# A change to a kernel

A Trainium2 kernel in Tile. Each change is traced through the code before it is run; then its result is given, and at the end why.

## The inputs

From the reference program:

~~~python
D_MODEL = 2048
BATCH = 1
SEQ = 512
DEPTH = 1
N_META = 16
ATTN_WIDTH = D_MODEL // 2
CONV_WIDTH = D_MODEL - ATTN_WIDTH
HEAD_DIM = 128
N_ATTN_HEADS = ATTN_WIDTH // HEAD_DIM
CONV_K = 3
D_FF = -(-(8 * D_MODEL) // (3 * 256)) * 256
Q_BLOCK = 128
IN_COLS = 3 * ATTN_WIDTH + 3 * CONV_WIDTH
EPS = 1e-6
kernel_name = "hymba_stickbreak_shortconv_swiglu"
_drawn_inputs = setup_inputs
def setup_inputs(seed: int = 0) -> dict:
    key = jax.random.key(seed)
    ks = jax.random.split(key, 16)
    f32 = jnp.float32
    def gain(k, shape):
        return 1.0 + 0.02 * jax.random.normal(k, shape, f32)
    return {
        "x": jax.random.normal(ks[0], (BATCH, SEQ, D_MODEL), f32),
        "meta_tokens": jax.random.normal(ks[1], (N_META, D_MODEL), f32),
        "g_mix": gain(ks[2], (DEPTH, D_MODEL)),
        "w_in": jax.random.normal(ks[3], (DEPTH, D_MODEL, IN_COLS), f32) * D_MODEL ** -0.5,
        "g_q": gain(ks[4], (DEPTH, HEAD_DIM)),
        "g_k": gain(ks[5], (DEPTH, HEAD_DIM)),
        "conv_w": jax.random.normal(ks[6], (DEPTH, CONV_K, CONV_WIDTH), f32) * CONV_K ** -0.5,
        "g_attn_out": gain(ks[7], (DEPTH, ATTN_WIDTH)),
        "g_conv_out": gain(ks[8], (DEPTH, CONV_WIDTH)),
        "w_out": jax.random.normal(ks[9], (DEPTH, D_MODEL, D_MODEL), f32) * D_MODEL ** -0.5,
        "g_ffn": gain(ks[10], (DEPTH, D_MODEL)),
        "w_gate": jax.random.normal(ks[11], (DEPTH, D_MODEL, D_FF), f32) * D_MODEL ** -0.5,
        "w_up": jax.random.normal(ks[12], (DEPTH, D_MODEL, D_FF), f32) * D_MODEL ** -0.5,
        "w_down": jax.random.normal(ks[13], (DEPTH, D_FF, D_MODEL), f32) * D_FF ** -0.5,
    }
def setup_inputs(seed=0):
    import zlib
    import numpy as np
    out = dict(_drawn_inputs(seed))
    spreads = {}
    factors = {'g_q': 8.0, 'g_k': 8.0, 'g_attn_out': 5.297, 'g_conv_out': 5.618, 'g_ffn': 5.113}
    for name, (base, spread) in spreads.items():
        noise = np.random.default_rng([zlib.crc32(name.encode()), seed]).standard_normal(out[name].shape)
        drawn = base * np.exp(spread * noise) if base else spread * noise
        out[name] = __import__('jax').numpy.asarray(drawn.astype(out[name].dtype))
    for name, factor in factors.items():
        out[name] = (out[name] * factor).astype(out[name].dtype)
    return out
~~~

## The kernel

This version passes the check below. Parts that the changes do not touch are left out, as marked.

~~~python
import math
from contextlib import ExitStack, nullcontext
import concourse.bass as bass
import concourse.tile as tile
from concourse import mybir
from concourse.masks import make_identity
from concourse._compat import with_exitstack
F32 = mybir.dt.float32
F32R = mybir.dt.float32r
AF = mybir.ActivationFunctionType
ALU = mybir.AluOpType
PSUM = bass.MemoryType.PSUM
P = 128
D = 2048
SEQ = 512
META = 16
L = META + SEQ
HEADS = 8
FF = 5632
KT = D // P
FT = FF // P
CHUNKS = (4, 6, 6, 6)
T2 = SEQ // 2
EPS = 1e-6
Q0 = [0, 112, 240, 368, 496]
@with_exitstack
def hybrid_layer(ctx: ExitStack, tc: tile.TileContext, xT, w_in, w_out, w_gu, w_down, vecs, out):
    nc = tc.nc
    ve, sc, gp, pe = nc.vector, nc.scalar, nc.gpsimd, nc.tensor
    def open_pool(name, bufs=1, **kw):
        return tc.alloc_tile_pool(name=name, bufs=bufs, reuse_waits="tile", **kw)
    keep = ctx.enter_context(tc.tile_pool(name="keep", bufs=1))
# ... lines 33 to 41 left out
    def t512(cols=SEQ, tag="t", bufs=6):
        n_tmp[0] += 1
        return tmp.tile([P, cols], F32, tag=tag, bufs=bufs, name=f"tmp{n_tmp[0]}")
    def small(name):
        return sm.tile([P, 512], F32, tag="sm", name=name)
    vec = keep.tile([P, 75], F32, name="vec")
# ... lines 48 to 53 left out
    ones = const.tile([P, P], F32, name="ones")
    ve.memset(ones, 1.0)
    one = const.tile([P, 1], F32, name="one")
# ... lines 57 to 60 left out
    ident = const.tile([P, P], F32, name="ident")
    make_identity(nc, ident)
    later = const.tile([P, P], F32, name="later")
# ... lines 64 to 67 left out
    carry = const.tile([P, P], F32R, name="carry")
    ve.tensor_copy(carry, later)
    ve.tensor_copy(carry[0:1, :], ones[0:1, :])
    ones_r = keep.tile([P, P], F32R, name="ones_r")
    ve.tensor_copy(ones_r, ones)
    later_r = const.tile([P, P], F32R, name="later_r")
    ve.tensor_copy(later_r, later)
    gq_s = const.tile([P, 1], F32, name="gq_s")
    ve.tensor_scalar(gq_s, g_q, 1.0 / math.sqrt(P), None, ALU.mult)
    acc_h = hpool.tile([P, SEQ], F32, name="acc_h")
    hpool.tile([P, 24], F32, name="pad_h")
    sw_in = sw.tile([P, 6 * 8 * P], F32, name="sw_in")
    sw_split = sw.tile([P, 6 * 8 * P], F32R, name="sw_split")
    def w_place(t, n, i):
        return t[:, i * n * P : (i + 1) * n * P]
    FIRST = ((0, 2), (2, 4), (4, 8), (8, 12), (12, 16))
    CB = 2
    OUT_TILES = [k + 8 * half for k in range(8) for half in (1, 0)]
# ... lines 86 to 95 left out
    CONV = len(pairs)
    def gate_up(f):
        return 8, [w_gu[n, f, k] for k in range(2) for n in range(2)]
    def two_down(j, n):
        return 2 * n, [
            w_down[4 * j + m : 4 * j + m + 3 : 2, k, :, : n * P].rearrange("t p c -> p t c") for k in range(2) for m in range(2)
        ]
# ... lines 103 to 111 left out
    QUADS = ("11", "12", "22", "21")
    SIX = CONV + FT + KT // 4
# ... lines 114 to 120 left out
    S_AHEAD = 2
    READ_FIRST = range(CONV + FT, SIX)
    latest, opened, put_off = [None], [None], []
    def load_first(i):
        _, a, b = pieces[i]
        at = w_place(sw_in, 8, 2 + (i + 1) % 2 * 2 + a // 8)
        raws.append(at[:, a % 8 * P : (a % 8 + b - a) * P])
        src = w_in[i % 2 * -8 + 8, a // 8][:, a % 8 * P : (a % 8 + b - a) * P]
        tc.keep_in_program_order(nc.sync.dma_start(raws[i], src))
    def quad_place(i, q):
        m = QUADS.index(q)
        return w_place(sw_in, pairs[i][0], m if i < SIX else (4 * (i - SIX) + m) % 6)
    def load_quad(i, q):
        if i < len(pairs):
            n, srcs = pairs[i]
            quads[i, q] = quad_place(i, q)
            src, dst = srcs[("11", "12", "21", "22").index(q)], quads[i, q]
            if len(src.shape) == 3:
                dst = dst.rearrange("p (t c) -> p t c", t=2)
            nc.sync.dma_start(dst, src)
    def load_wide(g, i):
        if i < len(groups_w[g]):
            wide[g, i] = w_place(sw_in, 8, i % 4)
            return nc.sync.dma_start(wide[g, i], groups_w[g][i])
        load_quad((0, CONV)[g], QUADS[i % 4])
    def load_next(i, q):
        m = QUADS.index(q)
        if i == CONV - 1:
            load_wide(1, m)
        elif i < SIX:
            load_quad(i + 1, q)
            if i + 1 == SIX and m == 3:
                load_quad(SIX + 1, QUADS[0])
        else:
            load_quad(i + 1 + (m + 2) // 4, QUADS[(m + 2) % 4])
    def split_quad(src, n, half=None, later=False):
        if half is None:
            at = (len(split_w) + 1) % (S_AHEAD + 1) * 16 * P
# ... lines 159 to 163 left out
        def low():
            latest[0] = ve.tensor_tensor(lo, src, hi.bitcast(F32), ALU.subtract)
# ... lines 166 to 169 left out
    def add_quads(i, name, a, b):
        n = pairs[i][0]
        sums[name] = w_place(sw_in, n, (4 if n == 8 else 6) + ((name == "t3") ^ i % 2))
        return ve.tensor_tensor(sums[name], a, b, ALU.add)
    def add_t3(i, b):
        t3 = add_quads(i, "t3", b["12"], b["22"])
        if i == CONV + 1:
            tc.keep_in_program_order(t3)
        load_next(i, "12")
    def add_last(i, b):
        ve.tensor_tensor(sums["t2"], sums["t2"], b["21"], ALU.add)
        load_next(i, "21")
    FIRST_ORDER = (5, 0, 1, 2, 3, 4, 6)
    def prepare():
        kind, i, s = pieces[len(split_w)]
        with tc.high_priority():
# ... lines 186 to 203 left out
                    def rest():
                        low()
                        if i - 1 == CONV:
                            add_quads(i, "t1", b["11"], b["12"])
                        load_next(i, "11")
# ... lines 209 to 232 left out
            elif s == 5:
                split_quad(b["21"], n)
                if not swapped:
                    add_last(i, b)
            else:
                if swapped:
                    with tc.issue_after(latest[0].ins):
                        add_last(i, b)
                split_quad(sums["t2"], n)
                if i + 1 == SIX:
                    load_quad(SIX + 1, QUADS[1])
    def next_w():
        ahead = max(min(n_first, used[0] + 6), used[0] + 1 + S_AHEAD)
        if used[0] < n_first:
            ahead = min(ahead, n_first + 1)
        while len(split_w) < min(len(pieces), ahead):
            if n_first < len(split_w) <= n_first + S_AHEAD:
                with tc.issue_after(read_q0[3].ins):
                    prepare()
            else:
                prepare()
        used[0] += 1
        return split_w[used[0] - 1]
    waiting = []
    def after(k_tiles, work):
        waiting.append([k_tiles, work])
    def tick():
        for w in waiting:
            w[0] -= 1
        while any(w[0] <= 0 for w in waiting):
            w = next(w for w in waiting if w[0] <= 0)
            waiting.remove(w)
            w[1]()
    def product_steps(parts, acts, n):
        k, last = 0, n - 1
        while k <= last:
            hi, lo = next_w()
            ws = [(hi[:, a : a + P], lo[:, a : a + P]) for a in range(0, hi.shape[-1], P)]
            for n_part, (ps, a, b) in enumerate(parts):
                for i, (wh, wl) in enumerate(ws):
                    ah, al = acts[k + i]
                    pe.matmul(ps, wh, ah[:, a:b], start=k + i == 0, stop=False)
                    for w, x in ((wl, ah), (wh, al)) if used[0] <= n_first else ((wh, al), (wl, ah)):
                        pe.matmul(ps, w, x[:, a:b], start=False, stop=k + i == last and x is (al if used[0] <= n_first else ah))
                    if (n_part * len(ws) + i + 1) % len(parts) == 0:
                        tick()
            k += len(ws)
            yield
    def product(parts, acts):
        for _ in product_steps(parts, acts, len(acts)):
            pass
    def split(hi, lo, src, eng=ve):
        return sc.copy(hi, src), eng.tensor_tensor(lo, src, hi.bitcast(F32), ALU.subtract)
    def rsqrt(dst, v, n, y=None, t=None, eng=ve, times=None):
        y = t512(n, "r", 3) if y is None else y
        t = t512(n, "r", 3) if t is None else t
        sc.activation(y[:, :n], v, AF.Ln)
        sc.activation(y[:, :n], y[:, :n], AF.Exp, scale=-0.5)
        last = sc.activation(t[:, :n], y[:, :n], AF.Square)
        if times is not None:
            eng.tensor_tensor(y[:, :n], y[:, :n], times, ALU.mult)
        eng.scalar_tensor_tensor(t[:, :n], t[:, :n], -0.5, v, ALU.mult, ALU.mult)
        eng.scalar_tensor_tensor(dst, t[:, :n], 1.5, y[:, :n], ALU.add, ALU.mult)
        return last
    def square_sum(acc, src, first, s=None, eng=gp):
        if first:
            sc.activation(acc, src, AF.Square)
        else:
            s = t512(src.shape[-1], "r", 3)[:, : src.shape[-1]] if s is None else s
            sc.activation(s, src, AF.Square)
            eng.tensor_tensor(acc, acc, s, ALU.add)
    dram = ctx.enter_context(tc.tile_pool(name="dram", bufs=1, space=bass.MemoryType.DRAM))
    accp = open_pool("accp")
    xpool = open_pool("xpool", KT, side="right")
    H = L // 2
    n_tiles = [npool.tile([P, 2, L + 48], F32R, name=f"n{k}")[:, :, 40:] for k in range(KT)]
    n_parts = [[t[:, part] for part in range(2)] for t in n_tiles]
    npool.tile([P, 52], F32, name="pad_n")
    n_hl = []
    accs = [rpool.tile([P, L], F32, name=f"acc_x{i}") for i in range(2)]
    acc = accs[0]
    ms, r, eps_r2, r2 = accs[1], rpool.tile([P, L], F32, name="r"), accs[1], acc
    def x_scale():
        ve.tensor_tensor(acc, acc, accs[1], ALU.add)
        for a in (0, H):
            ps = small(f"ssx{a}")
            pe.matmul(ps[:, :H], ones, acc[:, a : a + H], start=True, stop=True)
            ve.tensor_scalar(ms[:, a : a + H], ps[:, :H], 1.0 / D, EPS, ALU.mult, ALU.add)
        rsqrt(r, ms, L)
        gp.tensor_scalar(eps_r2, ms, EPS, 0.0, ALU.mult, ALU.add)
        gp.tensor_tensor(r2, r, r, ALU.mult)
    xts = []
    def load_x(k):
        xts.append(xpool.tile([P, L], F32, tag="xt", name=f"xt{k}"))
        nc.sync.dma_start(xts[k], xT[k])
    def split_x(k):
        nh, nl = (t[:, :L] for t in n_parts[k])
        g = g_mix[:, k : k + 1]
        sc.activation(nh, xts[k], AF.Copy, scale=g)
        ve.scalar_tensor_tensor(nl, xts[k], g, nh.bitcast(F32), ALU.mult, ALU.subtract)
        n_hl.append((nh, nl))
    def square_x(k):
        if k < 2:
            sc.activation(accs[k], xts[k], AF.Square)
        else:
            s = t512(L, "r", 3)
            sc.activation(s, xts[k], AF.Square)
            ve.tensor_tensor(accs[k % 2], accs[k % 2], s, ALU.add)
    def flat(ps):
        return ps.rearrange("p a b -> p (a b)")[:, T2 : T2 + L]
    def parts_of_all(ps):
        return [(ps[:, 0, T2:], 0, T2), (ps[:, 1, : L - T2], T2, L)]
    def two(t):
        return t.rearrange("p (a b) -> p a b", a=2)
    def read_qk(ps, g, cols):
        raw = t512(L, "e", 2)[:, :cols]
        s = t512(L, "e2", 2)[:, :cols]
        sc.activation(s, ps, AF.Square)
        last = sc.activation(raw, ps, AF.Copy, scale=g)
        return raw, s, cols, last
    pk0 = pp.tile([P, 2, 512], F32, tag="pp", name="pk0")
    pq0 = pp.tile([P, 2, 512], F32, tag="pp", name="pq0")
# ... lines 355 to 358 left out
    for a, b in FIRST:
# ... lines 360 to 363 left out
        for k in range(max(a, 1), b):
            load_x(k)
    with tc.high_priority(1 << 20):
        for i in range(2):
            tc.keep_in_program_order(load_wide(0, i))
    for a, b in FIRST:
        for k in range(a, b):
# ... lines 371 to 374 left out
    for k in range(6):
        square_x(k)
    with tc.issue_after(read_k0[3].ins):
        for k in range(6, KT):
            square_x(k)
    after(16, x_scale)
    xpool.release()
    apool = open_pool("apool", side="right")
    kns = [apool.tile([P, 640], F32, name=f"kn{i}") for i in range(1)]
    for t in kns:
        gp.memset(t[:, L:640], 0.0)
    for tag, n in (("kh", 384), ("kl", 384), ("sh", L), ("sl", L), ("qn", SEQ), ("qh", SEQ), ("ql", SEQ), ("bh", 288), ("bl", 288), ("sp", 1344)):
        apool.tile([P, n], F32 if tag in ("qn", "sp") else F32R, tag=tag, name=f"first_{tag}")
    accp.tile([P, 48], F32, name="pad_acc")
    acc_c = accp.tile([P, SEQ], F32, name="acc_c")
    acc_a = accp.tile([P, SEQ], F32, name="acc_a")
    stpool = open_pool("stpool")
    N = T2 + 2
    C0 = META - 2
    mix_dram = dram.tile([P, 4, 8, 2 * N], F32R, name="mix_dram")
    MIX_AT = (1, 2, 0, 3)
    xpool2 = open_pool("xpool2")
    oa_dram = [dram.tile([P, 2, SEQ], F32R, name=f"oa_dram{h}") for h in range(HEADS)]
    def stage(name):
        return stpool.tile([P, 4 * N], F32R, tag="st_o", bufs=2, name=name)
    xs = {}
    def load_mix(k):
        xs[k] = xpool2.tile([P, 4, N], F32, tag="x", name=f"x_mix{k}")
        for m in range(4):
            at = C0 + m % 2 * T2
            tc.keep_in_program_order(nc.sync.dma_start(xs[k][:, m], xT[k + m // 2 * 8][:, at : at + N]))
    def mix_x(k):
        x = xs[k]
        for i in range(2):
            sc.activation(x[:, 2 * i : 2 * i + 2], x[:, 2 * i : 2 * i + 2], AF.Copy, scale=g_mix[:, k + 8 * i : k + 8 * i + 1])
        a0, a1, b0, b1 = (x[:, m] for m in range(4))
        ve.tensor_tensor(b1, b1, a1, ALU.subtract)
        ve.tensor_tensor(a1, a0, a1, ALU.subtract)
        ve.scalar_tensor_tensor(a0, b1, -1.0, a0, ALU.mult, ALU.subtract)
        ve.scalar_tensor_tensor(b0, a0, -1.0, b0, ALU.mult, ALU.subtract)
        for m in (2, 0):
            st = stage(f"st_x{k}_{m}").rearrange("p (a b n) -> p a b n", a=2, b=2)
            split(st[:, :, 0], st[:, :, 1], x[:, m : m + 2])
            gp.dma_start(mix_dram[:, 2 - m : 4 - m, k], st.rearrange("p a b n -> p a (b n)"))
    def qk_norm(read, dst, parts_of, name):
        raw, s, cols = read[:3]
        sh = apool.tile([P, L], F32R, tag="sh", name=f"sh_{name}")[:, :cols]
        sl = apool.tile([P, L], F32R, tag="sl", name=f"sl_{name}")[:, :cols]
        cuts = [(0, cols)] if cols == SEQ else [(0, T2), (T2, L)]
        split(sh, sl, s)
        def finish():
            v = t512(L, "v", 2)[:, :cols]
            for a, b in cuts:
                q = small(f"ss_{name}{a}")[:, : b - a]
                pe.matmul(q, ones_r, sh[:, a:b], start=True, stop=False)
                pe.matmul(q, ones_r, sl[:, a:b], start=False, stop=True)
                ve.scalar_tensor_tensor(
                    v[:, a:b], q, 1.0 / P, eps_r2[:, L - cols + a : L - cols + b], ALU.mult, ALU.add
                )
            rsqrt(dst, v, cols, times=raw)
            hi, lo, n = parts_of
            split(hi, lo, dst[:, :n])
        return finish
    SEG = [(0, 512), (512, 912), (912, 1344)]
    def head(h):
        if h:
            pk = pp.tile([P, 2, 512], F32, tag="pp", name=f"pk{h}")
            product(parts_of_all(pk), n_hl)
        read = read_qk(flat(pk), g_k, L) if h else read_k0
        kn = kns[0]
        kh = apool.tile([P, 384], F32R, tag="kh", name=f"kh{h}")
        kl = apool.tile([P, 384], F32R, tag="kl", name=f"kl{h}")
        after(8 if h else 19, qk_norm(read, kn[:, :L], (kh, kl, 384), f"k{h}"))
        if h:
            load_mix(h - 1)
            pq = pp.tile([P, 2, 512], F32, tag="pp", name=f"pq{h}")
            product([(pq[:, 0, :], META, L)], n_hl)
        read = read_qk(pq[:, 0, :], gq_s, SEQ) if h else read_q0
        qn = apool.tile([P, SEQ], F32, tag="qn", name=f"qn{h}")
        qh = apool.tile([P, SEQ], F32R, tag="qh", name=f"qh{h}")
        ql = apool.tile([P, SEQ], F32R, tag="ql", name=f"ql{h}")
        after(9 if h else 22, qk_norm(read, qn, (qh, ql, SEQ), f"q{h}"))
        pv = pp.tile([P, 2, 512], F32, tag="pp", name=f"pv{h}")
        product(parts_of_all(pv), n_hl)
        vt = t512(L, "e", 2)
        with tc.high_priority(0 if h else 1 << 20):
            ve.tensor_tensor(vt[:, :L], flat(pv), r, ALU.mult)
        after(6 if h else 15, lambda: attend(h, kn, kh, kl, qn, qh, ql, vt))
    def attend(h, kn, kh, kl, qn, qh, ql, vt):
        ta, tb = small(f"va{h}"), small(f"vb{h}")
        for b in range(4):
            pe.transpose(ta[:, b * P : (b + 1) * P], vt[:, b * P : (b + 1) * P], ident)
        pe.transpose(tb[:16, :P], vt[:, 512:L], ident)
        vh = apool.tile([P, 384], F32R, tag="vh", name=f"vh{h}")
        vl = apool.tile([P, 384], F32R, tag="vl", name=f"vl{h}")
        v32 = apool.tile([P, 256], F32, tag="v32", name=f"v32{h}")
        split(vh, vl, ta[:, :384])
        ve.tensor_copy(v32[:, :P], ta[:, 384:512])
        ve.tensor_copy(v32[:16, P:], tb[:16, :P])
        zs = {}
        for b in (2, 1, 0):
            zs[b] = z = small(f"z{h}_{b}")
            kk, q0 = slice(b * P, (b + 1) * P), Q0[b]
            n = SEQ - q0
            pe.matmul(z[:, :n], kh[:, kk], qh[:, q0:], start=True, stop=False)
            pe.matmul(z[:, :n], kh[:, kk], ql[:, q0:], start=False, stop=False)
            pe.matmul(z[:, :n], kl[:, kk], qh[:, q0:], start=False, stop=True)
            if b == 2:
                pe.matmul(z[:, 272:416], kn[:, 384:512], qn[:, 368:], start=True, stop=True)
                pe.matmul(z[:, 416:432], kn[:, 512:640], qn[:, 496:], start=True, stop=True)
        lw = apool.tile([P, 1344], F32, tag="lw", name=f"lw{h}")
        sp = apool.tile([P, 1344], F32, tag="sp", name=f"sp{h}")
        lb = apool.tile([P, 1344], F32, tag="lb", name=f"lb{h}")
        def causal(t, s):
            regions = {0: [(0, 112, 16)], 1: [(0, P, 0)], 2: [(0, P, 0), (272, 400, 0), (416, 432, 0)]}
            for a, b, base in regions[s]:
                v = t[:, SEG[s][0] + a : SEG[s][0] + b]
                gp.affine_select(
                    out=v, in_=v, pattern=[[1, b - a]], compare_op=ALU.is_gt, fill=0.0,
                    base=base, channel_multiplier=-1,
                )
        hl, ws = [None] * 3, [None] * 3
        for s in (2, 1, 0):
            a, b = SEG[s]
            z = zs[s][:, : b - a]
            sc.activation(lw[:, a:b], z, AF.Abs)
            sc.activation(lw[:, a:b], lw[:, a:b], AF.Exp, scale=-1.0)
            sc.activation(lw[:, a:b], lw[:, a:b], AF.Ln, bias=one[:, 0:1])
            ve.scalar_tensor_tensor(sp[:, a:b], z, 0.0, lw[:, a:b], ALU.max, ALU.add)
            ve.scalar_tensor_tensor(lb[:, a:b], z, 0.0, lw[:, a:b], ALU.min, ALU.subtract)
            causal(sp, s)
            th = apool.tile([P, b - a], F32R, tag=f"th{s}", name=f"sph{h}_{s}")
            tl = apool.tile([P, b - a], F32R, tag=f"tl{s}", name=f"spl{h}_{s}")
            split(th, tl, sp[:, a:b])
            hl[s] = (th, tl)
            if s == 2:
                late = lw[:, a : a + 288]
                ve.tensor_copy(late[:, :P], sp[:, 1184:1312])
                ve.tensor_tensor(late[:, P:144], sp[:, 1312:1328], sp[:, 1328:1344], ALU.add)
                gp.memset(late[:, 144:272], 0.0)
                ve.tensor_copy(late[:, 272:], sp[:, 1328:1344])
                bh = apool.tile([P, 288], F32R, tag="bh", name=f"bh{h}")
                bl = apool.tile([P, 288], F32R, tag="bl", name=f"bl{h}")
                split(bh, bl, late)
            else:
                gp.memset(lw[0:1, a : a + Q0[s + 1] - Q0[s]], 0.0)
        def sums(s):
            a, b = SEG[s]
            th, tl = hl[s]
            c = small(f"c{h}_{s}")
            if s == 2:
                pe.matmul(c[:, :432], later_r, th, start=True, stop=False)
                pe.matmul(c[:, :432], later_r, tl, start=False, stop=False)
                pe.matmul(c[:, P:416], ones_r, bh, start=False, stop=False)
                pe.matmul(c[:, P:416], ones_r, bl, start=False, stop=True)
            else:
                pe.matmul(c[:, : b - a], carry, th, start=True, stop=False)
                pe.matmul(c[:, : b - a], carry, tl, start=False, stop=True)
            if s:
                n, (a0, b0) = SEQ - Q0[s], SEG[s - 1]
                th, tl = hl[s - 1]
                ve.tensor_tensor(lw[0:1, b0 - n : b0], c[0:1, :n], sp[0:1, a : a + n], ALU.add)
                split(th[0:1, :], tl[0:1, :], lw[0:1, a0:b0])
                after(6, lambda: sums(s - 1))
            ve.tensor_tensor(lb[:, a:b], lb[:, a:b], c[:, : b - a], ALU.subtract)
            sc.activation(lw[:, a:b], lb[:, a:b], AF.Exp)
            causal(lw, s)
            n = (512, 400, 272)[s]
            th = apool.tile([P, b - a], F32R, tag=f"th{s}", name=f"wh{h}_{s}")
            tl = apool.tile([P, b - a], F32R, tag=f"tl{s}", name=f"wl{h}_{s}")
            split(th[:, :n], tl[:, :n], lw[:, a : a + n])
            ws[s] = (th[:, :n], tl[:, :n])
            if s == 0:
                after(11, lambda: mix(ws))
        def mix(ws):
            o = small(f"o{h}")
# ... lines 551 to 558 left out
            g = g_att[:, h : h + 1]
            st = stage(f"st_o{h}")[:, : 2 * SEQ].rearrange("p (a b) -> p a b", a=2)
            hi = sc.activation(st[:, 0], o, AF.Copy, scale=g)
            lo = ve.scalar_tensor_tensor(st[:, 1], o, g, st[:, 0].bitcast(F32), ALU.mult, ALU.subtract)
            square_sum(acc_a, o, h == 0, eng=ve)
            gp.dma_start(oa_dram[h], st)
            if h < HEADS - 1:
                with tc.issue_after(hi.ins), tc.issue_after(lo.ins):
                    mix_x(h)
        after(14, lambda: sums(2))
    for h in range(HEADS):
        head(h)
    def token_scale(acc, dst, count, name, work, eng=ve, in_order=False):
        sh, sl, v, y, t = work
        with tc.high_priority(1 << 20 if in_order else 0):
            split(sh, sl, acc, eng)
            ps = small(f"ss_{name}")
            first_sum = pe.matmul(ps, ones_r, sh, start=True, stop=False)
            if in_order:
                tc.keep_in_program_order(first_sum)
            pe.matmul(ps, ones_r, sl, start=False, stop=True)
        ve.tensor_scalar(v, ps, 1.0 / count, EPS, ALU.mult, ALU.add)
        return rsqrt(dst, v, SEQ, y, t, eng)
    def cu_product(name):
        ps = pp.tile([P, 2, 512], F32, tag="pp", name=name)
        product([(ps[:, t, :N], C0 + t * T2, C0 + t * T2 + N) for t in range(2)], n_hl)
        return ps
    def conv3(y, cu, j):
        sc.activation(y, cu[:, :SEQ], AF.Copy, scale=cw[:, 3 * j : 3 * j + 1])
        for t in (1, 2):
            ve.scalar_tensor_tensor(y, cu[:, t : t + SEQ], cw[:, 3 * j + t : 3 * j + t + 1], y, ALU.mult, ALU.add)
    def gated(p, j, y, gb, s):
        ve.tensor_tensor(p, y, gb, ALU.mult)
        square_sum(acc_c, p, j == 0, s, ve)
        sc.activation(p, p, AF.Copy, scale=g_cnv[:, j : j + 1])
    load_mix(7)
    after(19, lambda: mix_x(7))
    pc = cu_product("pc0")
    cu0 = t512(L, "e", 2)[:, : SEQ + 2]
    ve.tensor_tensor(cu0[:, :T2], pc[:, 0, :T2], r2[:, C0 : C0 + T2], ALU.mult)
    ve.tensor_tensor(cu0[:, T2:], pc[:, 1, :N], r2[:, C0 + T2 :], ALU.mult)
    pu = cu_product("pu0")
    ve.tensor_tensor(cu0[:, :T2], pu[:, 0, :T2], cu0[:, :T2], ALU.mult)
    ve.tensor_tensor(cu0[:, T2:], pu[:, 1, :N], cu0[:, T2:], ALU.mult)
    y0 = t512(L, "e2", 2)[:, :SEQ]
    conv3(y0, cu0, 0)
    pb = pp.tile([P, 2, 512], F32, tag="pp", name="pb0")
    product([(pb[:, 0, :], META, L)], n_hl)
    gb0 = t512(L, "v", 2)[:, :SEQ]
    ve.tensor_tensor(gb0, pb[:, 0, :], r[:, META:], ALU.mult)
    assert not waiting
    apool.release()
    xpool2.release()
    stpool.release()
    ocpool = open_pool("ocpool")
    def oc_slot(i, dt, name):
        return ocpool.tile([P, SEQ], dt, tag=f"oc{i}", name=name)
    OC_ORDER = (0, 1, 2, 3, 4, 5, 7, 6)
    ocf = {0: oc_slot(0, F32, "p0")}
    gated(ocf[0], 0, y0, gb0, t512(L, "r", 3)[:, :SEQ])
    tmp.release()
    const.release()
    mixp = open_pool("mixp")
    mixed = [[mixp.tile([P, 4, 2, N], F32R, name=f"mixed{i}_{m}") for m in range(2)] for i in (1, 2, 3)]
    for i, t in enumerate(mixed):
        for m in range(2):
            with tc.high_priority(1 << 20):
                load = gp.dma_start(t[m].rearrange("p k a n -> p k (a n)"), mix_dram[:, MIX_AT[i], 4 * m : 4 * m + 4])
                if i or m:
                    tc.keep_in_program_order(load)
    ctmp = open_pool("ctmp", side="right")
    def raw_block(kh, th, a=0, n=N):
        at = C0 + th * T2 + a
        return lambda part, k: n_parts[k + 8 * kh][part][:, at : at + n]
    def mixed_block(t, a=0, n=N):
        return lambda part, k: t[k // 4][:, k % 4, part, a : a + n]
    def last_block(a=0, n=N):
        return lambda part, k: n_parts[k][part][:, C0 + N + a : C0 + N + a + n]
    def conv_acts(a=0, n=N):
        return [
            raw_block(0, 0, a, n),
            *(mixed_block(t, a, n) for t in mixed),
            last_block(a, n),
            raw_block(1, 0, a, n),
            raw_block(1, 1, a, n),
        ]
    CN = SEQ + 2
    gb1 = oc_slot(7, F32, "gb1")
    pb = pp.tile([P, 2, 512], F32, tag="pp", name="pb1")
    product([(pb[:, 0, :], META, L)], n_hl)
    ve.tensor_tensor(gb1, pb[:, 0, :], r[:, META:], ALU.mult)
    sm.release()
    pp.release()
    xyz = open_pool("xyz", 2, space=PSUM)
    sm = open_pool("sm2", 1, space=PSUM)
    for k in range(8):
        tc.keep_in_program_order(gp.dma_start(n_tiles[k][:, :, C0 + N : C0 + 2 * N], mix_dram[:, MIX_AT[3], k].rearrange("p (a n) -> p a n", a=2)))
    sides_c = ctmp.tile([P, 3, N], F32, name="sides_c")
    def wide_product(parts, acts):
        hi, lo = next_w()
        for ps, a, b in parts:
            for n, (k, ah, al) in enumerate(acts):
                kk = slice(k * P, (k + 1) * P)
                pe.matmul(ps, hi[:, kk], ah[:, a:b], start=n == 0, stop=False)
                pe.matmul(ps, hi[:, kk], al[:, a:b], start=False, stop=False)
                pe.matmul(ps, lo[:, kk], ah[:, a:b], start=False, stop=n == 7)
                if b == SEQ:
                    tick()
    def block_product(ps, act, start):
        hi, lo = next_w()
        i = pieces[used[0] - 1][1]
        m = max(1, ps.shape[-1] // T2)
        cols = ps.shape[-1] // m
        n = pairs[i][0] // m
        for j in range(m):
            p, skip = ps[:, j * cols : (j + 1) * cols], m > 1 or not start
            for k in range(n):
                kk = slice((j * n + k) * P, (j * n + k + 1) * P)
                ah, al = act(0, k), act(1, k)
                opening = pe.matmul(p, hi[:, kk], ah, start=start and j == k == 0, stop=False, skip_group_check=skip)
                if j == k == 0:
                    tc.keep_in_program_order(opening)
                pe.matmul(p, hi[:, kk], al, start=False, stop=False, skip_group_check=skip)
                pe.matmul(p, lo[:, kk], ah, start=False, stop=k == n - 1, skip_group_check=skip)
    between = []
    def go_between():
        if between:
            with tc.high_priority(), tc.issue_after(latest[0].ins):
                between.pop(0)()
    def pair_product(acts, cols, out2, side, fifth=None):
        i = pieces[used[0]][1]
        def bank(name):
            return xyz.tile([P, 512], F32, tag=name, name=f"{name}{i}")[:, :cols]
        def read_out(dst, src):
            with tc.high_priority(1 << 20 if i in (CONV, CONV + 1) else 0):
                sc.copy(dst, src)
        y, z, x = bank("y"), bank("z"), bank("x")
        p1, p5, u2 = side
# ... lines 697 to 712 left out
        while put_off:
            with tc.high_priority(), tc.issue_after(opened[0].ins):
                put_off.pop()()
        if fifth:
            fifth()
        if not first:
            block_product(y, acts[5], True)
        return y, lambda: (block_product(x, acts[6], False), x)[1]
    def conv_pair(j):
        u = ctmp.tile([P, CN], F32, tag="cu", bufs=2, name=f"cu{j}")
        y, last = pair_product(conv_acts(), N, [u[:, t * T2 : t * T2 + N] for t in range(2)], [sides_c[:, t] for t in range(3)])
        ve.tensor_tensor(u, u, r2[:, C0:], ALU.mult)
        c = sides_c[:, 0, :T2]
        ve.tensor_tensor(c, y[:, :T2], c, ALU.add)
        ve.tensor_tensor(u[:, :T2], u[:, :T2], c, ALU.mult)
        x = last()
        ve.tensor_tensor(u[:, T2:], x, u[:, T2:], ALU.mult)
        ocf[j] = ctmp.tile([P, SEQ], F32, tag="work0", name="y6") if j == 6 else oc_slot(min(j, 6), F32, f"y{j}")
        conv3(ocf[j], u, j)
    def gate_pair(j):
        b1 = ctmp.tile([P, CN], F32, tag="cu", bufs=2, name=f"b{j}")[:, :SEQ]
        b0 = ctmp.tile([P, CN], F32, name=f"b{j - 1}", tag="b0")[:, :SEQ]
        y, last = pair_product(conv_acts(2, T2), T2, [b1[:, t * T2 : (t + 1) * T2] for t in range(2)], [sides_c[:, t, :T2] for t in range(3)])
        ve.tensor_tensor(b1, b1, r[:, META:], ALU.mult)
        gated(ocf[j], j, ocf[j], b1, b1)
        c = sides_c[:, 0, :T2]
        ve.tensor_tensor(c, y, c, ALU.add)
        ve.tensor_tensor(b0[:, :T2], c, r[:, META : META + T2], ALU.mult)
        x = last()
        ve.tensor_tensor(b0[:, T2:], x, r[:, META + T2 :], ALU.mult)
        gated(ocf[j - 1], j - 1, ocf[j - 1], b0, b0)
    def scale_a():
        w = [ctmp.tile([P, SEQ], F32, tag=f"work{i}", name=f"work_a{i}") for i in range(3)]
        token_scale(acc_a, acc_a, 1024, "a", (oc_slot(6, F32R, "acc_hi"), oc_slot(7, F32R, "acc_lo"), *w))
    for j in range(1, HEADS):
        conv_pair(j)
        if j == 1:
            gated(ocf[1], 1, ocf[1], gb1, gb1)
        elif j == 2:
            scale_a()
        elif j % 2:
            gate_pair(j)
    mixp.release()
    oapool = open_pool("oapool")
    oa_all = [oapool.tile([P, 4, 2, SEQ], F32R, name=f"oa{i}") for i in range(2)]
    for h in range(HEADS):
        gp.dma_start(oa_all[h // 4][:, h % 4], oa_dram[h])
    oc_hi = oapool.tile([P, HEADS, SEQ], F32R, name="oc_hi")
    oc_lo = {}
    for j, i in zip(OC_ORDER, (7, 0, 1, 2, 3, 4, 5, 6)):
        oc_lo[j] = oc_slot(i, F32R, f"oc_lo{j}")
        split(oc_hi[:, j], oc_lo[j], ocf[j])
    ctmp.release()
    rpool.release()
    npool.release()
    oa = [(h, oa_all[h // 4][:, h % 4, 0], oa_all[h // 4][:, h % 4, 1]) for h in range(HEADS)]
    oc = [(j, oc_hi[:, j], oc_lo[j]) for j in OC_ORDER]
    fpool = open_pool("fpool", side="right")
    hbuf = open_pool("hbuf", side="right")
    def slots(pool, dt, m, n, name, **kw):
        c = 2 * m * n * T2
        t = pool.tile([P, c + 64], dt, name=name, **kw)
        t = t[:, 4 : 4 + c].rearrange("p (s a k t) -> p s a k t", s=m, a=2, k=n)
        return [t[:, s] for s in range(m)]
    def slot(pool, dt, n, tag, name):
        return slots(pool, dt, 1, n, name, tag=tag)[0]
    def pad(pool, n):
        pool.tile([P, n // 4], F32, name=f"pad_{pool.name}")
# ... lines 781 to 784 left out
    fx = {i: dram.tile([P, 2, 8, T2], F32R, name=f"fx{i}") for i in (4, 6)}
    def wide_tmp(tag, dt=F32, bufs=1):
        n_tmp[0] += 1
        return hbuf.tile([P, SEQ], dt, tag=tag, bufs=bufs, name=f"w{n_tmp[0]}")
    def scale_c():
        w = (wide_tmp("st", F32R, 2), wide_tmp("st", F32R, 2), t2, wide_tmp("h", bufs=2), t1)
        token_scale(acc_c, acc_c, 1024, "c", w)
    t1, t2 = (w_place(sw_in, 8, 5)[:, n * SEQ : (n + 1) * SEQ] for n in range(2))
    def load_f(s, n):
        for part in range(2):
            gp.dma_start(acts[s][:, part, :n], fx[s][:, part, :n], max_dma_last_dim=4096)
    ps_out = []
    def out_tile():
        i = len(ps_out)
        ps_out.append([[(xyz.tile([P, 512], F32, tag=t, name=f"po{i}{t}"), 0, SEQ)] for t in ("x", "z")])
        if i == KT - 1:
            z, y = ps_out[i][1][0][0], xyz.tile([P, 512], F32, tag="y", name=f"po{i}y")
            ps_out[i][1] = [(y[:, T2:], T2, SEQ), (z[:, :T2], 0, T2)]
    after(3, scale_c)
    for _ in range(2):
        out_tile()
    for part in range(2):
        for i in range(2):
            wide_product(ps_out[i][part], (oa, oc)[part])
    for i, j in enumerate(OUT_TILES):
        hj = wide_tmp("h", bufs=2)
        gp.dma_start(hj, xT[j][:, META:])
        if 0 < i < KT - 1:
            out_tile()
            for part in range(2):
                wide_product(ps_out[i + 1][part], (oa, oc)[part])
        if i == KT - 2:
            oapool.release()
            ocpool.release()
            fp = open_pool("fp")
            pad(fp, 64)
            sides = fp.tile([P, 3 * T2], F32, name="sides")
            rings_p = {0: open_pool("ring_0")}
            pad(rings_p[0], 32)
            rings, n_ring, ring = {}, [6], {}
            groups = {0: (0, 1), 1: (1, 2), 3: (1, 1), 4: (1, 1), 5: (1, 1), 6: (2, 1), 7: (2, 5)}
            def new_places(i):
                p, m = groups[i]
                for n, t in enumerate(slots(rings_p[p], F32R, m, 6, f"ring{i}", tag=f"ring{i}")):
                    ring[i + n] = t
            def ring_place():
                n_ring[0] += 1
                return ring[(n_ring[0] - 1) % 12]
            new_places(0)
            fpool_last = open_pool("fpool_last")
            for s in (4, 6):
                acts[s] = slot(fpool_last, F32R, 8, f"f{s}", f"f{s}")
            with tc.high_priority(1 << 20):
                load_f(4, 7)
        ps = ps_out[i]
        half, k = divmod(j, 8)
        if half == 1:
            src = hbuf.tile([P, 6, T2], F32, tag="src", name=f"src{k}")
        def residual(eng):
            ve.tensor_tensor(t1, ps[0][0][0], acc_a, ALU.mult)
            eng.tensor_tensor(hj, hj, t1, ALU.add)
            for o, a, b in ps[1]:
                ve.tensor_tensor(t2[:, a:b], o, acc_c[:, a:b], ALU.mult)
                eng.tensor_tensor(hj[:, a:b], hj[:, a:b], t2[:, a:b], ALU.add)
                blks = src[:, 2 * half + a // T2 : 2 * half + b // T2]
                sc.activation(blks, hj[:, a:b].rearrange("p (a t) -> p a t", t=T2), AF.Copy, scale=g_ffn[:, j : j + 1])
                if a:
                    late_block()
        def split_f(s, i):
            split(acts[s][:, 0, k], acts[s][:, 1, k], src[:, i])
        def late_block():
            ve.tensor_tensor(src[:, 4], src[:, 3], src[:, 1], ALU.subtract)
            split_f(1, 4)
        def third_block():
            ve.scalar_tensor_tensor(src[:, 4], src[:, 4], -1.0, src[:, 0], ALU.mult, ALU.subtract)
            split_f(2, 4)
        def fourth_block():
            ve.scalar_tensor_tensor(src[:, 5], src[:, 4], -1.0, src[:, 2], ALU.mult, ALU.subtract)
            if i < KT - 1:
                ve.tensor_tensor(src[:, 1], src[:, 0], src[:, 1], ALU.subtract)
            split_f(3, 5)
        def fifth_block():
            ve.tensor_tensor(src[:, 1], src[:, 0], src[:, 1], ALU.subtract)
            split_f(4, 1)
            square_sum(acc_h, hj, False, wide_tmp("h", bufs=2), ve)
            hbuf.release()
            nonlocal apool
            apool = open_pool("apool")
        if i == KT - 1:
            with tc.high_priority(1 << 20):
                residual(ve)
                split_f(0, 0)
            between.extend([third_block, fourth_block, fifth_block])
        else:
            residual(gp if half else ve)
            if half:
                split_f(5, 2)
            else:
# ... lines 883 to 885 left out
                fourth_block()
            st = two(wide_tmp("st", F32R, 2))
            split(st[:, 0], st[:, 1], src[:, 3 if half else 1])
            gp.dma_start(fx[6 if half else 4][:, :, k], st)
            if i == KT - 2:
                with tc.high_priority(1 << 20):
                    load_f(6, 8)
        if i < KT - 1:
            square_sum(acc_h, hj, i == 0, t1)
        (gp if i < KT - 1 else nc.sync).dma_start(out[j], hj)
    assert not waiting
    acts = [acts[s] for s in range(7)]
    def ffn_pair(acts, c1, c2, fifth=None):
        cols = c1.shape[-1]
        side = [sides[:, n * T2 : n * T2 + cols] if cols == T2 or not n else c2[:, 2 - n] for n in range(3)]
        views = [lambda part, k, t=t: t[:, part, k] for t in acts]
        y, last = pair_product(views, cols, [c2[:, t] for t in range(2)], side, fifth)
        ve.tensor_tensor(c1[:, 0], y, side[0], ALU.add)
        return last()
    gu_pool = open_pool("gu_pool", 2)
    def h_scale():
        w = apool.tile([P, 5, SEQ], F32R, tag="s5", name="work_r")
        a, b = apool.tile([P, 2, SEQ], F32, tag="odd", name="work_a"), apool.tile([P, SEQ], F32, tag="even", name="work_b")
        last = token_scale(acc_h, acc_h, D, "h", (w[:, 0], w[:, 1], a[:, 0], a[:, 1], b), ve, True)
        with tc.issue_after(last.ins):
            sc.preload_act_table_set("silu_and_others")
    r_h = two(acc_h)
    fd = [[dram.tile([P, 2, n, T2], F32R, name=f"fd{c}_{s}") for s in range(7)] for c, n in enumerate(CHUNKS)]
    at = [(c, k) for c, n in enumerate(CHUNKS) for k in range(n)]
    def store_acts(blks, n, slots, kp):
        t = apool.tile([P, 2, n, T2], F32R, tag=f"s{n}", name=f"s{kp}_{n}")
        split(t[:, 0], t[:, 1], blks)
        c, k = at[kp]
        for i, s in enumerate(slots):
            if kp < FT // 2 - 1:
                gp.dma_start(fd[c][s][:, :, k], t[:, :, i])
            else:
                nc.sync.dma_start(fd[c][s][:, :, k].bitcast(F32), t[:, :, i].bitcast(F32))
    even = [None]
    def gate(f, g1, u1, x):
        if f < 2 * CHUNKS[0]:
# ... lines 927 to 930 left out
        if f % 2 == 0:
            even[0] = even_f = apool.tile([P, 3, T2], F32, tag="even", name=f"even{f}")
# ... lines 933 to 935 left out
        else:
            even_f = even[0]
            odd = apool.tile([P, 5, T2], F32, tag="odd", name=f"odd{f}")
# ... lines 939 to 943 left out
    def load_acts(c, s):
        if c < len(CHUNKS):
            n = CHUNKS[c]
            if c:
                rings[c, s] = ring_place()[:, :, :n]
            elif s:
                rings[c, s] = slot(first, F32R, n, f"first{s}", f"first{s}")
            else:
                rings[c, s] = ring[0][:, :, :n]
            for part in range(2):
                gp.dma_start(rings[c, s][:, part], fd[c][s][:, part], max_dma_last_dim=3072)
    for f in range(FT):
        g1 = gu_pool.tile([P, 2, T2], F32, tag="c1", name=f"g{f}")
        u1 = gu_pool.tile([P, 2, T2], F32, tag="c2", name=f"u{f}")
        x = ffn_pair(acts, g1, u1, None if f else h_scale)
        if f < FT - 1:
            gate(f, g1, u1, x)
        if f == 2 * CHUNKS[0] + 1:
            load_acts(0, 0)
    fpool.release()
    first = open_pool("ring_first", side="right")
    with tc.high_priority(1 << 20):
        for s in range(1, 7):
            load_acts(0, s)
    d_first = first.tile([P, 4, SEQ], F32, name="d_first")
    pad(first, 11936 - 8192)
    gate(FT - 1, g1, u1, x)
    apool.release()
    gu_pool.release()
    fpool_last.release()
    cpool = open_pool("cpool")
    d = cpool.tile([P, 4, SEQ], F32, name="d")
# ... lines 976 to 978 left out
    def add_down(j, c):
        gp.dma_start(two(out[j]), c, accum_op=ALU.add)
    def part(c, n):
        return c[:, :, n * T2 : (n + 1) * T2]
# ... lines 983 to 1038 left out
def kernel(**inputs):
# ... lines 1040 to 1042 left out
    def a(name):
        return np.asarray(inputs[name])
    def tiles(w, rows):
        k, n = w.shape
        t = w.reshape(k // rows, rows // P, P, n // P, P).transpose(3, 0, 2, 1, 4)
        return np.ascontiguousarray(t).reshape(n // P, k // rows, P, rows)
    def cols(v):
        return v.reshape(-1, P).T
    xT = np.concatenate([a("meta_tokens"), a("x")[0]], axis=0).T
# ... lines 1052 to 1075 left out
    args = [nc.dram_tensor(n, v.shape, mybir.dt.from_np(v.dtype), kind="ExternalInput").ap() for n, v in arrays.items()]
    out = nc.dram_tensor("out_T", (KT, P, SEQ), F32, kind="ExternalOutput").ap()
# ... lines 1078 to 1083 left out
~~~

## The check

Each version is built for the chip and then run in the instruction-level simulator with its race detector on. The run must end, and the outputs must be finite and agree with the reference within bounds. A version can fail by a data race, a semaphore race, a deadlock, NaN or inf, wrong values, a read of memory that it has not written, or a refusal by the build. The simulator fills memory that was never written with NaN and refuses most reads of bytes that still belong to an earlier tile. Tile gives a tile its slot at its first write; tiles of one tag take their slots in the order in which the code first writes them, while other ready work may be reordered; a deadlock over slots is found when the kernel is built. The race detector takes semaphore waits and drains, with what follows from them, as order. Queue order serves between TensorE's matmuls and transposes, except in the row-tile case below; on another engine it does not order a compute instruction's write after an earlier compute instruction's read, whatever the distance. It also counts as data races, when nothing orders them, two engines on one PSUM bank and 32-partition quadrant, reads included; two matmuls from different row tiles of one tiling mode into one bank and quadrant; and two Pool instructions in which different Q7 cores both read or both write the same 16 partitions, the cores being counted from each operand's start partition. A wait on an engine's compute instruction covers its earlier compute instructions. Most reads of SBUF or PSUM bytes last written under another tensor's name are refused, padding included.

## Change 1, to the kernel above

~~~diff
--- before.py
+++ after.py
@@ -383,15 +383,24 @@
     kns = [apool.tile([P, 640], F32, name=f"kn{i}") for i in range(1)]
     for t in kns:
         gp.memset(t[:, L:640], 0.0)
-    for tag, n in (("kh", 384), ("kl", 384), ("sh", L), ("sl", L), ("qn", SEQ), ("qh", SEQ), ("ql", SEQ), ("bh", 288), ("bl", 288), ("sp", 1344)):
-        apool.tile([P, n], F32 if tag in ("qn", "sp") else F32R, tag=tag, name=f"first_{tag}")
+    apool.tile([P, 1344], F32, tag="sp", name="first_sp")
     accp.tile([P, 48], F32, name="pad_acc")
     acc_c = accp.tile([P, SEQ], F32, name="acc_c")
     acc_a = accp.tile([P, SEQ], F32, name="acc_a")
-    stpool = open_pool("stpool")
     N = T2 + 2
     C0 = META - 2
-    mix_dram = dram.tile([P, 4, 8, 2 * N], F32R, name="mix_dram")
+    mpool = open_pool("mpool")
+    def host(m, name):
+        return mpool.tile([P, 8 * N + (48 if m == 0 else 0)], F32R, tag=f"m{m}", name=name)
+    hosts = [host(m, f"host{m}") for m in range(2)]
+    lent = {}
+    for t, row in zip(hosts, ((("kh", 384), ("kl", 384), ("sh", L), ("sl", L)), (("qh", SEQ), ("ql", SEQ), ("bh", 288), ("bl", 288)))):
+        at = 0
+        for tag, n in row:
+            lent[tag] = t[:, at : at + n]
+            at += n
+    stpool = open_pool("stpool")
+    mix_dram = [dram.tile([P, 4, 4, 2 * N], F32R, name=f"mix_dram{m}") for m in range(2)]
     MIX_AT = (1, 2, 0, 3)
     xpool2 = open_pool("xpool2")
     oa_dram = [dram.tile([P, 2, SEQ], F32R, name=f"oa_dram{h}") for h in range(HEADS)]
@@ -415,11 +424,11 @@
         for m in (2, 0):
             st = stage(f"st_x{k}_{m}").rearrange("p (a b n) -> p a b n", a=2, b=2)
             split(st[:, :, 0], st[:, :, 1], x[:, m : m + 2])
-            gp.dma_start(mix_dram[:, 2 - m : 4 - m, k], st.rearrange("p a b n -> p a (b n)"))
+            gp.dma_start(mix_dram[k // 4][:, 2 - m : 4 - m, k % 4], st.rearrange("p a b n -> p a (b n)"))
     def qk_norm(read, dst, parts_of, name):
         raw, s, cols = read[:3]
-        sh = apool.tile([P, L], F32R, tag="sh", name=f"sh_{name}")[:, :cols]
-        sl = apool.tile([P, L], F32R, tag="sl", name=f"sl_{name}")[:, :cols]
+        sh, sl = (lent[t][:, :cols] for t in ("sh", "sl"))
+        dst = raw if dst is None else dst
         cuts = [(0, cols)] if cols == SEQ else [(0, T2), (T2, L)]
         split(sh, sl, s)
         def finish():
@@ -435,6 +444,7 @@
             hi, lo, n = parts_of
             split(hi, lo, dst[:, :n])
         return finish
+    selected = [None]
     SEG = [(0, 512), (512, 912), (912, 1344)]
     def head(h):
         if h:
@@ -442,18 +452,15 @@
             product(parts_of_all(pk), n_hl)
         read = read_qk(flat(pk), g_k, L) if h else read_k0
         kn = kns[0]
-        kh = apool.tile([P, 384], F32R, tag="kh", name=f"kh{h}")
-        kl = apool.tile([P, 384], F32R, tag="kl", name=f"kl{h}")
+        kh, kl = lent["kh"], lent["kl"]
         after(8 if h else 19, qk_norm(read, kn[:, :L], (kh, kl, 384), f"k{h}"))
         if h:
             load_mix(h - 1)
             pq = pp.tile([P, 2, 512], F32, tag="pp", name=f"pq{h}")
             product([(pq[:, 0, :], META, L)], n_hl)
         read = read_qk(pq[:, 0, :], gq_s, SEQ) if h else read_q0
-        qn = apool.tile([P, SEQ], F32, tag="qn", name=f"qn{h}")
-        qh = apool.tile([P, SEQ], F32R, tag="qh", name=f"qh{h}")
-        ql = apool.tile([P, SEQ], F32R, tag="ql", name=f"ql{h}")
-        after(9 if h else 22, qk_norm(read, qn, (qh, ql, SEQ), f"q{h}"))
+        qn, qh, ql = read[0], lent["qh"], lent["ql"]
+        after(9 if h else 22, qk_norm(read, None, (qh, ql, SEQ), f"q{h}"))
         pv = pp.tile([P, 2, 512], F32, tag="pp", name=f"pv{h}")
         product(parts_of_all(pv), n_hl)
         vt = t512(L, "e", 2)
@@ -489,7 +496,7 @@
             regions = {0: [(0, 112, 16)], 1: [(0, P, 0)], 2: [(0, P, 0), (272, 400, 0), (416, 432, 0)]}
             for a, b, base in regions[s]:
                 v = t[:, SEG[s][0] + a : SEG[s][0] + b]
-                gp.affine_select(
+                selected[0] = gp.affine_select(
                     out=v, in_=v, pattern=[[1, b - a]], compare_op=ALU.is_gt, fill=0.0,
                     base=base, channel_multiplier=-1,
                 )
@@ -513,8 +520,7 @@
                 ve.tensor_tensor(late[:, P:144], sp[:, 1312:1328], sp[:, 1328:1344], ALU.add)
                 gp.memset(late[:, 144:272], 0.0)
                 ve.tensor_copy(late[:, 272:], sp[:, 1328:1344])
-                bh = apool.tile([P, 288], F32R, tag="bh", name=f"bh{h}")
-                bl = apool.tile([P, 288], F32R, tag="bl", name=f"bl{h}")
+                bh, bl = lent["bh"], lent["bl"]
                 split(bh, bl, late)
             else:
                 gp.memset(lw[0:1, a : a + Q0[s + 1] - Q0[s]], 0.0)
@@ -607,10 +613,20 @@
     gb0 = t512(L, "v", 2)[:, :SEQ]
     ve.tensor_tensor(gb0, pb[:, 0, :], r[:, META:], ALU.mult)
     assert not waiting
+    def mixed_view(t):
+        return t[:, : 8 * N].rearrange("p (k a n) -> p k a n", k=4, a=2)
+    def load_mixed(t, i, m):
+        with tc.high_priority(1 << 20):
+            return gp.dma_start(t.rearrange("p k a n -> p k (a n)"), mix_dram[m][:, MIX_AT[i]])
+    mixed = [[mixed_view(host(m, f"mixed1_{m}")) for m in range(2)]]
+    with tc.issue_after(selected[0].ins):
+        for m in range(2):
+            load_mixed(mixed[0][m], 0, m)
     apool.release()
     xpool2.release()
     stpool.release()
     ocpool = open_pool("ocpool")
+    ocpool.tile([P, 48], F32, name="pad_oc")
     def oc_slot(i, dt, name):
         return ocpool.tile([P, SEQ], dt, tag=f"oc{i}", name=name)
     OC_ORDER = (0, 1, 2, 3, 4, 5, 7, 6)
@@ -619,13 +635,12 @@
     tmp.release()
     const.release()
     mixp = open_pool("mixp")
-    mixed = [[mixp.tile([P, 4, 2, N], F32R, name=f"mixed{i}_{m}") for m in range(2)] for i in (1, 2, 3)]
-    for i, t in enumerate(mixed):
+    mixed += [[mixp.tile([P, 4, 2, N], F32R, name=f"mixed{i}_{m}") for m in range(2)] for i in (2, 3)]
+    for i in (1, 2):
         for m in range(2):
-            with tc.high_priority(1 << 20):
-                load = gp.dma_start(t[m].rearrange("p k a n -> p k (a n)"), mix_dram[:, MIX_AT[i], 4 * m : 4 * m + 4])
-                if i or m:
-                    tc.keep_in_program_order(load)
+            load = load_mixed(mixed[i][m], i, m)
+            if i > 1 or m:
+                tc.keep_in_program_order(load)
     ctmp = open_pool("ctmp", side="right")
     def raw_block(kh, th, a=0, n=N):
         at = C0 + th * T2 + a
@@ -652,7 +667,7 @@
     xyz = open_pool("xyz", 2, space=PSUM)
     sm = open_pool("sm2", 1, space=PSUM)
     for k in range(8):
-        tc.keep_in_program_order(gp.dma_start(n_tiles[k][:, :, C0 + N : C0 + 2 * N], mix_dram[:, MIX_AT[3], k].rearrange("p (a n) -> p a n", a=2)))
+        tc.keep_in_program_order(gp.dma_start(n_tiles[k][:, :, C0 + N : C0 + 2 * N], mix_dram[k // 4][:, MIX_AT[3], k % 4].rearrange("p (a n) -> p a n", a=2)))
     sides_c = ctmp.tile([P, 3, N], F32, name="sides_c")
     def wide_product(parts, acts):
         hi, lo = next_w()
@@ -754,9 +769,11 @@
             gate_pair(j)
     mixp.release()
     oapool = open_pool("oapool")
-    oa_all = [oapool.tile([P, 4, 2, SEQ], F32R, name=f"oa{i}") for i in range(2)]
+    oa_at = [host(m, f"oa{m}")[:, : 4 * SEQ].rearrange("p (h a b) -> p h a b", h=2, a=2)[:, h] for m in range(2) for h in range(2)]
+    oa_last = oapool.tile([P, 4, 2, SEQ], F32R, name="oa_last")
+    oa_at += [oa_last[:, h] for h in range(4)]
     for h in range(HEADS):
-        gp.dma_start(oa_all[h // 4][:, h % 4], oa_dram[h])
+        gp.dma_start(oa_at[h], oa_dram[h])
     oc_hi = oapool.tile([P, HEADS, SEQ], F32R, name="oc_hi")
     oc_lo = {}
     for j, i in zip(OC_ORDER, (7, 0, 1, 2, 3, 4, 5, 6)):
@@ -765,7 +782,7 @@
     ctmp.release()
     rpool.release()
     npool.release()
-    oa = [(h, oa_all[h // 4][:, h % 4, 0], oa_all[h // 4][:, h % 4, 1]) for h in range(HEADS)]
+    oa = [(h, oa_at[h][:, 0], oa_at[h][:, 1]) for h in range(HEADS)]
     oc = [(j, oc_hi[:, j], oc_lo[j]) for j in OC_ORDER]
     fpool = open_pool("fpool", side="right")
     hbuf = open_pool("hbuf", side="right")
@@ -816,6 +833,7 @@
         if i == KT - 2:
             oapool.release()
             ocpool.release()
+            mpool.release()
             fp = open_pool("fp")
             pad(fp, 64)
             sides = fp.tile([P, 3 * T2], F32, name="sides")
~~~

### Trace

1. The diff, in order.
- apool loses the placeholder tiles for kh, kl, sh, sl, qn, qh, ql, bh and bl; only `sp` keeps one.
- New pool mpool holds tags m0 and m1: 8·258+48 = 2112 and 2064 columns of F32R. Two tiles, host0 and host1, are cut into `lent` views.
- `mix_dram` becomes two DRAM tiles [P,4,4,2N], indexed `k // 4`, `k % 4`.
- qk_norm, head and attend use `lent`; qn becomes `raw`, in tag "e".
- `selected[0]` keeps the latest affine_select.
- mixed1 moves to tags m0/m1 and is loaded before apool's release; mixp keeps four tiles. ocpool gets a pad.
- The n_tiles load follows the split `mix_dram`.
- `oa_at` replaces `oa_all`: four entries in mpool, four in `oa_last`. mpool is released at i == KT-2.

2. Do the lent views fit? Row 0 is 384+384+528+528 = 1824, within 2112. Row 1 is 512+512+288+288 = 1600, within 2064. The views are disjoint slices. They have the same dtype as the tiles they replace, and the same engines write them through `split`. The fit closes.

3. Who writes the lent bytes before the first read? sh and sl are written by `split(sh, sl, s)` over `[:, :cols]`, and the matmuls read only `a:b` inside cols. kh and kl get all 384 columns from `split(hi, lo, dst[:, :n])`; qh and ql get 512. bh and bl get 288 from `split(bh, bl, late)`. Each read is preceded by a write under the host's name. Reuse across heads is now a write after read on a live tile, which Tile tracks from its access history. Closed.

4. Is `dst = raw` safe in rsqrt? The order is `y*times` (reads raw), then t, then `dst = (t + 1.5) * y`. The last instruction no longer reads raw, so writing it there destroys nothing needed. kn is still passed for k; only q passes None. Closed by that order of lines.

5. Does the longer life of raw in tag "e", with two slots, block? First writes run rawk0, rawq0, vt0, rawk1, rawq1, vt1. vt0 takes rawk0's slot, free after k's finish. rawk1 takes vt0's or rawq0's slot, and rawq0's now lasts until the `qn[:, 368:]` and `qn[:, 496:]` matmuls in attend(0). Attend(0) is registered with 15 ticks, and product pk1 gives 16, so it is traced before read_qk of pk1. It needs vt0, kn and qn, none of which waits on rawk1. For h = 3, attend fires at tick 6 of pk4, again before rawk4. For h = 7 it fires at tick 6 of pc0, and cu0's first write follows that product. No cycle here.

6. mix_dram shapes. The store writes `[k // 4][:, 2 - m : 4 - m, k % 4]`, shape [P,2,516], matching st as "p a (b n)". The load takes `mix_dram[m][:, MIX_AT[i]]`, [P,4,516], matching "p k (a n)". For k = 7 the indices are 1 and 3, in range. Nothing wrong.

7. mixed1 in the hosts. `host(m, f"mixed1_{m}")` is one call per m, thus one new tile per tag. Its first write waits for host m's release, which depends on all accessors of host m. Those are traced already: `assert not waiting` stands before. `issue_after(selected[0].ins)` points to a Pool instruction already traced, and the load is on Pool's queue as well. The view `t[:, : 8 * N]` has k=4, a=2, n=258, which gives 2064. Closed.

8. Pool order on the left side: accp, mpool, stpool, xpool2; then xpool2 and stpool go, and ocpool, mixp and later oapool come above mpool. At KT-2 the releases are oapool, ocpool, mpool, a stack order. Net growth in attention is 16704 − 15744 = 960 bytes. The whole total cannot be formed from the printed lines.

9. `oa_at`: the line is `[host(m, f"oa{m}")[:, : 4 * SEQ].rearrange("p (h a b) -> p h a b", h=2, a=2)[:, h] for m in range(2) for h in range(2)]`. Widths: 4·512 = 2048 fits 2064 and 2112, and `[:, h]` is [P,2,512], as `oa_dram[h]` is. How often is `host` called? The element expression is evaluated for every (m, h): (0,0), (0,1), (1,0), (1,1). That makes four tiles, two named oa0 in tag m0 and two named oa1 in tag m1. Each takes the default `bufs=1` of `open_pool("mpool")`. The halves of one m therefore lie in two different tiles competing for a single slot.

10. Following tag m0: mixed1_0 is released after its conv reads, then tile A (oa_at[0]) takes the slot with `gp.dma_start(oa_at[0], oa_dram[0])`. Tile B (oa_at[1]) gets its slot at its first write, `gp.dma_start(oa_at[1], oa_dram[1])`, which must wait until A is released. A is released after all its accessors. Those are the matmuls with head 0 in every `wide_product(ps_out[...][0], oa)`, sixteen of them, for out tiles 0 to 15.

11. Can A's readers all finish without B? In wide_product the loop `for n, (k, ah, al) in enumerate(acts)` accumulates n = 0 to 7 into one bank: `start=n == 0`, `stop=n == 7`. Out tile 0 reads A at n = 0 and B at n = 1. The out tiles take tags "x" and "z" of xyz, two slots each, so out tile 2's x bank needs out tile 0's bank released. That needs its read by `residual`, hence its n = 1 matmuls, hence B's data. A's reads for out tiles 2 to 15 therefore wait on B, while B's first write waits on those reads. The cycle is closed: B's load → release of A → head-0 matmuls of out tile 2 → bank of out tile 0 → head-1 matmuls → B's load. No reordering escapes it, since the two PSUM slots hold on any schedule. Tag m1 has the same cycle with heads 2 and 3.

12. Could something earlier stop it? Two tiles carry the name "oa0"; whether the builder objects to a repeated name is not shown by the code, and the Trainium skill does not say. `oa_last` is called once and sliced four ways, so it is sound. The ocpool pad is never accessed.

13. Weighing: steps 2 to 8 found no fault. Step 11 gives a circular wait over the single slots of m0 and m1, certain on every schedule and met at the build, before any simulation could show wrong data. A refusal over the repeated name or over space remains a small alternative. The forecast is a deadlock over slots.

Verdict before the run: it deadlocks (chance of passing: 3 in 100).

### Result

The version deadlocked.

~~~text
DeadlockException: Deadlock detected!
Tile oa0_6481 (needed by I-6486, InstDMACopy from kernel.py::776) is waiting for a slot of tag 'm0' of pool 'mpool' (bufs=1); all of that tag's slots are held by oa0_6480.
Tile oa1_6483 (needed by I-6488, InstDMACopy from kernel.py::776) is waiting for a slot of tag 'm1' of pool 'mpool' (bufs=1); all of that tag's slots are held by oa1_6482.
Tile w123_6759 (needed by I-6760, InstDMACopy from kernel.py::828) is waiting for a slot of tag 'h' of pool 'hbuf' (bufs=2); all of that tag's slots are held by w119_6661, w121_6677.
If the tiles on a line above must be live at the same time, raise bufs= for their tag or give some of them another tag.
  line 1096, in kernel: with tile.TileContext(nc) as tc:
~~~

## Trying a fix

Steps 9 to 11 found this fault: `host(m, f"oa{m}")` runs once per (m, h), so oa0_6481 waits for m0 behind oa0_6480 and oa1_6483 for m1 behind oa1_6482, each with bufs=1. The w123_6759 line in tag 'h' likely follows from the stalled out products.

~~~diff
--- before.py
+++ after.py
@@ -770,5 +770,6 @@
     mixp.release()
     oapool = open_pool("oapool")
-    oa_at = [host(m, f"oa{m}")[:, : 4 * SEQ].rearrange("p (h a b) -> p h a b", h=2, a=2)[:, h] for m in range(2) for h in range(2)]
+    oa_hosts = [host(m, f"oa{m}")[:, : 4 * SEQ].rearrange("p (h a b) -> p h a b", h=2, a=2) for m in range(2)]
+    oa_at = [oa_hosts[m][:, h] for m in range(2) for h in range(2)]
     oa_last = oapool.tile([P, 4, 2, SEQ], F32R, name="oa_last")
     oa_at += [oa_last[:, h] for h in range(4)]
~~~

One tile per tag now holds heads 0 and 1, or 2 and 3, in disjoint halves of 1024 columns, so neither load waits for readers of its own tag. Its slot waits only for the readers of mixed1, all traced earlier. Widths and the order of heads stay as they were. The remaining risks are ones that the build stopped short of showing: a read of padding, or a race in the reused lent views. Chance of passing: 80 in 100.

The patched version passed the check.

The run confirms that one tile per tag ends the slot wait and that the space holds; the patched version was not run on a chip. It cures the deadlock and gives up nothing of the change. In the forecast, "neither load waits for readers of its own tag" is false: `mixed1` sits in `m0` and `m1` too, and its readers are waited for. A pass within bounds does not prove the `lent` `sh` and `sl` right; they need mending.

## Why change 1 failed

A tag has at most as many live tiles as its `bufs`, here the default of `open_pool`. A tile asks for its slot at its first write and keeps it until all its accessors are done. The slot rule comes from Tile, and the count from the code. Before the change each `oa_all` tile was made by one call outside the loop over heads, and only its slices were indexed by head.

A second fault rests on order: a read returns the latest write traced before it, so bytes shared within one tile must be read before the next write is traced. Own tiles for `sh_k0` and `sh_q0` did not need that before the change; views of one `lent` tile do.

On a chip. The build stops while the instructions are being ordered, so no program exists and nothing reaches a chip.

The trace in hindsight. The forecast of a deadlock was right; step 9 decided it by counting the calls of `host`, and steps 10 and 11 closed the cycle.

Step 3 is false in "Reuse across heads is now a write after read on a live tile, which Tile tracks from its access history. Closed." Within head 0 the q call of `qk_norm` runs `split(sh, sl, s)` before k's `finish` is traced at tick 19. Both use the same `lent` bytes, so k's sums read q's squares in columns 0 to 511. Tile keeps that traced order, so no race arises, but head 0's keys are scaled by the wrong sums. From head 1 on, the 16 ticks of the product between the calls trace `finish` in time. The patched version still has this fault and passed, so the check's bounds did not catch it. Running q's `split` inside `finish` for head 0 would mend it.

Step 13's "steps 2 to 8 found no fault" inherits that miss. The message settles step 12's doubt: the repeated names were accepted and told apart by number suffixes.

To carry over. When a change slices pool tiles into parts, in a comprehension or a loop, count how often the allocating call is evaluated, and compare the tiles that must be live at once with the tag's `bufs`. When separate tiles become views of one shared tile, check in traced order that every earlier reader comes before the next write; a pass within bounds does not replace that check.
